# A change to a kernel

A Trainium2 kernel in Tile for eight cores. Each change is traced through the code before it is run; then its result is given, and at the end why.

## The inputs

From the reference program:

~~~python
D_MODEL = 1024
BATCH = 1
SEQ = 128
DEPTH = 2
DEC_BATCH = 1
DEC_SEQ = 512
PAST_LEN = 128
GRID_W = 64
MIX_WIDTH = D_MODEL
A_WIDTH = MIX_WIDTH // 2
A_HEADS = 4
A_DV = A_WIDTH // A_HEADS
A_DK = A_DV
QK = A_HEADS * A_DK
CONV_K = 3
DELTA_CHUNK = 64
B_WIDTH = MIX_WIDTH // 4
B_GROUPS = 4
B_GC = B_WIDTH // B_GROUPS
SGU_CHUNK = 128
C_WIDTH = MIX_WIDTH - A_WIDTH - B_WIDTH
POOL_WINDOWS = (2, 4, 8, 16)
C_GC = C_WIDTH // len(POOL_WINDOWS)
IN_SPLITS = (QK, QK, A_WIDTH, A_WIDTH, 2 * A_HEADS, 2 * A_HEADS, B_WIDTH, B_WIDTH, C_WIDTH)
IN_COLS = sum(IN_SPLITS)
FF_HIDDEN = ((8 * D_MODEL // 3 + 255) // 256) * 256
N_MOD = 6
EPS = 1e-6
kernel_name = 'hybrid_delta_sgu_pool_dit_step'
_first_inputs = setup_float32
_narrow_inputs = setup_float32
~~~

The reference program's inputs, by name, type and shape, before any split over the cores:

~~~text
x_prompt: bfloat16 [1, 128, 1024]
x_sample: bfloat16 [1, 512, 1024]
state_delta: bfloat16 [1, 2, 2, 4, 128, 128]
c: bfloat16 [1, 1024]
c_ctx: bfloat16 [1024]
w_in: bfloat16 [2, 1024, 2832]
conv_w: bfloat16 [2, 3, 1536]
a_log: bfloat16 [2, 2, 4]
dt_bias: bfloat16 [2, 2, 4]
delta_norm_g: bfloat16 [2, 128]
sgu_norm_g: bfloat16 [2, 256]
w_spatial: bfloat16 [2, 4, 128, 128]
b_spatial: bfloat16 [2, 4, 128]
w_pool: bfloat16 [2, 4, 64, 64]
pool_scale: bfloat16 [2, 256]
w_out: bfloat16 [2, 1024, 1024]
norm1_g: bfloat16 [2, 1024]
norm2_g: bfloat16 [2, 1024]
w_mod: bfloat16 [2, 1024, 6144]
b_mod: bfloat16 [2, 6144]
w_gu: bfloat16 [2, 1024, 5632]
w_down: bfloat16 [2, 2816, 1024]
norm_f: bfloat16 [1024]
~~~

## The kernel

This version passes the check below. Parts that the changes do not touch are left out, as marked.

~~~python
import numpy as np
import ml_dtypes
from concourse import mybir, bass
BF = mybir.dt.bfloat16
F32 = mybir.dt.float32
AF = mybir.ActivationFunctionType
ALU = mybir.AluOpType
AX = mybir.AxisListType
# ... lines 9 to 14 stand in the diff
def input_shard_spec():
    a8 = ("core_a", "core_b", "hbm")
    hd = ("core_a", "core_b")
    return {
        "x_prompt": (None, a8, None),
        "x_sample": (None, a8, None),
        "state_delta": (None, None, "hbm", hd, None, None),
        "w_down": (None, a8, None),
        "w_spatial": (None, hd, None, None),
# ... lines 24 to 32 left out
def _consts():
# ... lines 34 to 44 left out
    for g, win in enumerate((2, 4, 8, 16)):
        for which, seg in enumerate((64, 128)):
            for t in range(128):
                s0 = (t // seg) * seg
                p = t - s0
                lo = min(max(p - win // 2, 0), seg)
                hi = min(max(p + win - win // 2, 0), seg)
                pool[g, s0 + lo:s0 + hi, which * 128 + t] += 1.0 / (hi - lo)
# ... lines 53 to 60 left out
def kernel(tc, ins, outs):
    nc = tc.nc
    V, A, G, T, SP = nc.vector, nc.scalar, nc.gpsimd, nc.tensor, nc.sync
# ... lines 64 to 74 left out
    ds = bass.ds
    from contextlib import ExitStack
    with ExitStack() as es:
        P = es.enter_context(tc.sbuf_pool(name="persist", bufs=1))
        W2 = es.enter_context(tc.sbuf_pool(name="work", bufs=2))
        W1 = es.enter_context(tc.sbuf_pool(name="work1", bufs=1))
# ... lines 81 to 83 left out
        def big(nm):
            return PB.tile([128, 1024], F32, name=nm, tag="big")
        def sm(nm):
            return PS.tile([128, 512], F32, name=nm, tag="sm")
        def pt(shape, dt, nm, tag=None):
            return P.tile(shape, dt, name=nm, tag=tag or nm)
        def regs(eng):
            p = eng.partition_id()
            return eng.snap(p), eng.snap(p // 2), eng.snap(p % 2)
        pid, hh, hf = regs(SP)
# ... lines 94 to 99 stand in the diff
        tri = cd[:, 0:128]
        mneg = cd[:, 128:256]
        nm1 = cd[:, 256:384]
        def nml(l):
            return cd[:, 384 + (l - 1) * 64:384 + l * 64]
        poolm = pt([128, 256], BF, "poolm")
        per = pt([128, 4], F32, "per")
        pec = pt([128, 256], F32, "pec")
        dm = pt([128, 2], F32, "dm")
# ... lines 109 to 114 left out
        s0 = pt([128, 2, 128], BF, "s0")
# ... lines 116 to 118 left out
        def act(*a, **kw):
            return chained(lambda: A.activation(*a, **kw))
# ... lines 121 to 128 left out
        def expset():
            chained(lambda: A.preload_act_table_set("natural_log_exp_and_others"))
        def siluset():
            chained(lambda: A.preload_act_table_set("silu_and_others"))
        SP.dma_start(out=stA[0:8, :], in_=ins["c"][0].rearrange("(a b) -> a b", b=128))
        SP.dma_start(out=stA[8:16, :], in_=ins["c_ctx"][:].rearrange("(a b) -> a b", b=128))
        A.dma_start(out=Iw[:], in_=id_d[:, :])
        A.dma_start(out=xl[0:64, :], in_=ins["x_sample"][0])
        A.dma_start(out=xl[64:80, :], in_=ins["x_prompt"][0])
        A.dma_start(out=pec[:], in_=col_d[:, :])
        def load_mod(l, j, gate=None):
# ... lines 140 to 143 left out
            SP.dma_start(out=dst[:], in_=wv[j][:, :, ds(pid * 128, 128)])
            return dst
        bmv = ins["b_mod"][:, :].rearrange("l (j b p) -> (l j) b p", b=8, p=128)
        SP.dma_start(out=stA[16:28, :], in_=bmv[:, ds(pid, 1), :].rearrange("a b p -> a (b p)"))
        G.dma_start(out=stA[28:30, :], in_=ins["norm1_g"][:, :])
        G.dma_start(out=stA[30:32, :], in_=ins["norm2_g"][:, :])
        wm_sc = load_mod(0, 1)
        wm_sh = load_mod(0, 0)
        SP.dma_start(out=per[:], in_=row_d[ds(pid, 1), :, :].rearrange("a p n -> (a p) n"))
        V.memset(stB[:], 1.0)
        cwv = ins["conv_w"][:, :, :].rearrange("l t (c h n) -> (l t) c h n", c=3, h=4)
        for c in range(3):
            SP.dma_start(out=stB[8 + c * 6:14 + c * 6, :], in_=cwv[:, c, ds(hh, 1), :].rearrange("a b n -> a (b n)"))
        SP.dma_start(out=dm[:], in_=dir_d[ds(hf, 1), :, :].rearrange("a p n -> (a p) n"))
        JJ = pt([128, 2, 128], BF, "JJ")
        G.dma_start(out=cd[:], in_=cdir_d[:, :])
        G.dma_start(out=adt[:, 0:2], in_=ins["a_log"][:, :, :].flatten().partition_broadcast(128))
        G.dma_start(out=adt[:, 2:4], in_=ins["dt_bias"][:, :, :].flatten().partition_broadcast(128))
        G.dma_start(out=stB[0:8, :], in_=ins["norm_f"][:].rearrange("(a b) -> a b", b=128))
        G.dma_start(out=stB[26:28, :], in_=ins["delta_norm_g"][:, :])
        G.dma_start(out=stB[28:30, 32:64], in_=ins["pool_scale"][:, :])
        G.dma_start(out=stB[28:30, 96:128], in_=ins["pool_scale"][:, :])
        G.dma_start(out=stB[30:32, :], in_=ins["b_spatial"][:, 0, :])
# ... lines 167 to 169 left out
        V.memset(epc[:], EPS)
        epo = pt([128, 1], F32, "epo")
        V.memset(epo[:], EPS * EPS * 128)
        def wi_load(w, l, which):
# ... lines 174 to 182 left out
            for o, n, c in cols:
                SP.dma_start(out=w[:, :, o:o + n], in_=wv[:, :, c:c + n] if isinstance(c, int) else wv[:, :, ds(c, n)])
# ... lines 185 to 228 left out
        pm = sm("pm0")
# ... lines 230 to 268 left out
        def send(nm, hh_):
            XA = [(pt([128, 4, 512], BF, f"XS{i}{nm}", f"XS{i}"), pt([128, 4, 128], BF, f"XP{i}{nm}", f"XP{i}")) for i in range(2)]
            aps = [[t[:] for t in x] for x in XA]
            with tc.collective(replica_groups=GRP, shared_outs=aps[0] + aps[1], sems=2) as cc:
                incs = []
                for i in range(2):
                    incs.append(sum(cc.remote_dma_broadcast_einops(r8k(XA[i][j]), hh_[i][j][:], remote_sem=cc.sems[i], repeat="R p k f -> S p k R f") for j in range(2)))
# ... lines 276 to 304 left out
        def r8(ap):
            return ap.rearrange("p (r n) -> p r n", r=8)
        def proj(ps, w, c0, c1, XA_, ks=range(8)):
# ... lines 308 to 314 left out
        ep = pt([128, 8, 3, 80], BF, "ep")
        ysd = pt([128, 5, 128], BF, "ysd")
# ... lines 317 to 333 left out
        pv = pt([128, 32], F32, "pv")
# ... lines 335 to 354 left out
        def gate_w(l, w):
            g_ = pt([128, 8, 2], BF, f"gw{l}", "gw")
            v_ = w[:, :, 512:528].rearrange("p k (g i) -> p k g i", i=8)[:, :, :, ds(gi, 1)].rearrange("p k g i -> p k (g i)")
# ... lines 358 to 368 left out
        G.tensor_copy(gate[:], XA[1][1][:, 0, 0:1])
        def after(dst):
            G.tensor_copy(dst, gate[0:dst.shape[0], :])
# ... lines 372 to 376 left out
        G.dma_start(out=sng[:], in_=ins["sgu_norm_g"][:, :].flatten().partition_broadcast(128))
        G.dma_start(out=wsp[:], in_=ins["w_spatial"][:, 0].rearrange("l t s -> t l s"))
        G.dma_start(out=wpl[:], in_=ins["w_pool"][:, 0].rearrange("l c d -> c l d"))
        G.dma_start(out=s0[:], in_=ins["state_delta"][0, :, 0, 0].rearrange("l k e -> k l e"))
        def load_wo(l):
# ... lines 382 to 386 left out
            for d_ in range(2):
                for i_, r0 in enumerate((512, 768)):
                    o_ = d_ * 64 + i_ * 32
                    SP.dma_start(out=b_[o_:o_ + 32], in_=wov[r0:r0 + 256, :].rearrange("(h d p) n -> d p h n", d=2, p=32)[d_])
            SP.dma_start(out=a_[:], in_=wov[0:512, :].rearrange("(r p) n -> p r n", p=128))
            return a_, b_
        def load_ff(l):
            gv = ins["w_gu"][l].rearrange("(k p) n -> p k n", p=128)
            g_ = pt([128, 8, 704], BF, f"wg{l}", "wg")
            d_ = pt([128, 3, 1024], BF, f"wd{l}", "wd")
            after(g_[:, 0, 0:1])
            after(g_[:, 0, 352:353])
            after(d_[:, 0, 0:1])
            after(d_[0:96, 2, 0:1])
            SP.dma_start(out=g_[:, :, 0:352], in_=gv[:, :, ds(pid * 352, 352)])
            SP.dma_start(out=g_[:, :, 352:704], in_=gv[:, :, ds(2816 + pid * 352, 352)])
            SP.dma_start(out=d_[:, 0:2, :], in_=ins["w_down"][l][0:256, :].rearrange("(k p) n -> p k n", p=128))
            SP.dma_start(out=d_[0:96, 2, :], in_=ins["w_down"][l][256:352, :])
            return g_, d_
        def late_consts():
            diags(1)
            sgh = pt([128, 64], F32, "sgh")
            V.tensor_scalar(sgh[:], sng[:], 0.5, None, ALU.mult)
            bsh = pt([128, 2], F32, "bsh")
            V.tensor_scalar(bsh[:], pv[:, 30:32], 0.5, None, ALU.mult)
            pws = sm("pws")
            for l in range(2):
                T.matmul(pws[:, l * 128:(l + 1) * 128], lhsT=wsp[:, l, :], rhs=I, start=True, stop=True)
            wsT = pt([128, 2, 128], BF, "wsT")
            V.tensor_copy(wsT[:], pws[:, 0:256].rearrange("p (l n) -> p l n", l=2))
            wp2 = pt([64, 2, 128], BF, "wp2")
            V.memset(wp2[:], 0.0)
            for d_ in range(2):
                V.tensor_scalar(wp2[:, :, d_ * 64 + 32:d_ * 64 + 64], wpl[:], dm[0:64, d_:d_ + 1], None, ALU.mult)
            return sgh, bsh, wsT, wp2
# ... lines 422 to 427 left out
        GR = ((0, 3), (3, 5))
        a2a = dict(rearrange="R p S f -> S p R f")
        gather = dict(repeat="R p f -> S p R f")
        def mods(l, pm, o):
            modmm(pm, o * 2, slabs[l * 4 + o])
        def mods_out(l, pm):
            n, b0 = (4, 0) if l == 0 else (6, 4)
            m = pt([128, n, 2], F32, f"ml{l}")
            V.tensor_tensor(m[:], pm[:, 0:2 * n].rearrange("p (a s) -> p a s", s=2), mb_[:, b0:b0 + n].unsqueeze(2).to_broadcast([128, n, 2]), ALU.add)
            V.tensor_tensor(m[:], m[:], mg_[:, b0:b0 + n].unsqueeze(2).to_broadcast([128, n, 2]), ALU.mult)
            ML_ = pt([128, 8, 2 * n], F32, f"ML{l}")
            return ML_[:], m[:].rearrange("p a b -> p (a b)"), gather
        def mixer(l, w, gw, XA_):
# ... lines 441 to 446 stand in the diff
            def sel_a(c, ps, parts=(0, 1)):
                if c not in qts:
                    qts[c] = W2.tile([128, 640], BF, name="qt", tag="qt")
                for i in parts:
                    o, n = ((0, 512), (512, 128))[i]
                    A.activation(qts[c][:, o:o + n], ps[:, o:o + n], AF.Identity, scale=dm[:, 0:1])
            def sel_v(c, ps, parts=(0, 1)):
                for i in parts:
                    if i == 0:
                        V.scalar_tensor_tensor(qf[c][:, 1:513], ps[:, 511::-1], dm[:, 1:2], qts[c][:, 0:512], ALU.mult, ALU.add)
                    else:
                        V.scalar_tensor_tensor(qf[c][:, 515:643], ps[:, 639:511:-1], dm[:, 1:2], qts[c][:, 512:640], ALU.mult, ALU.add)
            def conv_feat(c, pc, tps=range(3)):
                for tp_ in tps:
                    D = dg[:, l * 9 + c * 3 + tp_, :]
                    T.matmul(pc[:, 0:512], lhsT=D, rhs=qf[c][:, tp_:tp_ + 512], start=(tp_ == 0), stop=(tp_ == 2))
                    T.matmul(pc[:, 512:640], lhsT=D, rhs=qf[c][:, 514 + tp_:514 + tp_ + 128], start=(tp_ == 0), stop=(tp_ == 2))
            def conv_tok(c, pc, t):
                o = t * 128 if t < 4 else 514
                for tp_ in range(3):
                    T.matmul(pc[:, t * 128:(t + 1) * 128], lhsT=qf[c][:, o + tp_:o + tp_ + 128], rhs=dg[:, l * 9 + c * 3 + tp_, :],
                             start=(tp_ == 0), stop=(tp_ == 2))
            def pj(ps, c, k0, k1):
                proj(ps, w, c * 128, c * 128 + 128, XA_, range(k0, k1))
# ... lines 471 to 476 stand in the diff
            sel_v(1, psk, (0,))
            sel_a(1, psk, (1,))
            pgt = sm("pgt")
            for t in range(5):
                for k in range(8):
                    T.matmul(pgt[:, t * 2:t * 2 + 2], lhsT=lhx(t, k), rhs=gw[:, k, :], start=(k == 0), stop=(k == 7))
            gt = W2.tile([128, 2, 5], F32, name="gt", tag="gt")
            V.tensor_tensor(gt[:], pgt[:, 0:10].rearrange("p (t g) -> p g t", g=2), dtb[:, l, :].unsqueeze(2).to_broadcast([128, 2, 5]), ALU.add)
            ab = W2.tile([128, 2, 5], F32, name="ab", tag="ab")
            V.scalar_tensor_tensor(ab[:], gt[:], -1.0, gt[:], ALU.mult, ALU.max)
            sel_v(1, psk, (1,))
            act(ab[:], ab[:], AF.Exp, scale=-1.0)
            act(ab[:], ab[:], AF.Ln, bias=1.0)
            siluset()
            psq = big("psq")
            pj(psq, 0, 0, 5)
            V.scalar_tensor_tensor(ab[:], gt[:], 0.0, ab[:], ALU.max, ALU.add)
            V.tensor_tensor(ab[:], ab[:], cfc[:, l, :].unsqueeze(2).to_broadcast([128, 2, 5]), ALU.mult)
            hl_ = W2.tile([128, 2, 2, 5], BF, name="hl", tag="hl")
            V.tensor_copy(hl_[:, 0], ab[:])
            V.tensor_tensor(hl_[:, 1], ab[:], hl_[:, 0], ALU.subtract)
            pc = big("pcf")
            conv_feat(1, pc)
            kc = pt([128, 640], BF, "kc")
            act(kc[:], pc[:, 0:640], AF.Silu)
            expset()
            hlv = hl_[:].rearrange("p h c t -> p (h c) t")
            pgf = sm("pgf")
            for t0, t1 in ((0, 4), (4, 5)):
                for r_ in range(2):
                    sl = hlv[:, :, t0:t1]
                    T.matmul(pgf[:, 0:20].rearrange("p (a t) -> p a t", t=5)[:, :, t0:t1], lhsT=JJ[:, r_, :], rhs=sl[:, :, ::-1] if r_ else sl,
                             start=(r_ == 0), stop=(r_ == 1))
            gf4 = pgf[:, 0:20].rearrange("p (h c t) -> p h c t", h=2, c=2)
            ghl = W2.tile([128, 2, 5], BF, name="ghl", tag="ghl")
            V.tensor_copy(ghl[:], gf4[:, :, 1, :])
            lb = W2.tile([128, 2, 5], F32, name="lb", tag="lb")
            V.tensor_copy(lb[:], gf4[:, :, 0, :])
            V.tensor_tensor(lb[:, 0], lb[:, 0], lb[:, 1], ALU.add)
            pj(psq, 0, 5, 8)
            pgc = sm("pgc")
# ... lines 518 to 521 left out
            gcs = W2.tile([128, 2, 5], F32, name="gcs", tag="gcs")
            V.tensor_copy(gcs[:], pgc[:, 0:10].rearrange("p (a t) -> p a t", t=5))
            ex = W2.tile([128, 3, 5], F32, name="ex", tag="ex")
            V.tensor_tensor(ex[:, 1, :], gcs[:, 1], gcs[:, 0], ALU.subtract)
            sqk = W1.tile([128, 640], BF, name="sqk", tag="sqk")
            V.tensor_tensor(sqk[:], kc[:], kc[:], ALU.mult)
            qraw = W1.tile([128, 640], BF, name="qraw", tag="qraw")
            V.tensor_copy(qraw[:], psq[:, 0:640])
            pEs = [sm("pEA"), sm("pEB")]
# ... lines 531 to 534 left out
            def decay_mm(g):
                u0, u1 = GR[g]
                T.matmul(u5(pEs[g][:, 0:(u1 - u0) * 128]), lhsT=I, rhs=mneg.unsqueeze(1).to_broadcast([128, u1 - u0, 128]), start=True, stop=False)
                for u in range(u0, u1):
                    for hl in range(2):
                        T.matmul(cu(pEs, u), lhsT=ghl[:, hl, u:u + 1].to_broadcast([128, 128]), rhs=tri, start=False, stop=(hl == 1 and u == u1 - 1))
            decay_mm(0)
            pn = sm("pn")
# ... lines 543 to 545 left out
            pkT = big("pkT")
            for t in range(5):
                T.matmul(pkT[:, t * 128:(t + 1) * 128], lhsT=kc[:, t * 128:(t + 1) * 128], rhs=I, start=True, stop=True)
            lnn = W2.tile([128, 5], F32, name="lnn", tag="lnn")
            lcj = W2.tile([128, 2, 5], F32, name="lcj", tag="lcj")
            act(lnn[:], pn[:, 0:5], AF.Ln, bias=epc[:, 0:1])
            V.tensor_tensor(lcj[:, 0], lb[:, 0, :], lnn[:], ALU.subtract)
            V.tensor_tensor(lcj[:, 1], lcj[:, 0], gcs[:, 0], ALU.subtract)
            V.tensor_tensor(ex[:, 1, :], ex[:, 1, :], lcj[:, 0], ALU.add)
            dec = pt([128, 5, 128], BF, "dec")
            for t in range(5):
                act(dec[:, t, :], cu(pEs, t), AF.Exp, bias=lcj[:, 1, t:t + 1])
            ktm = pt([128, 5, 128], BF, "ktm")
            V.tensor_copy(ktm[:], u5(pkT[:, 0:640]))
            pkk = [sm("pkA"), sm("pkB")]
# ... lines 561 to 563 left out
            psv = big("psv")
            pj(psv, 2, 0, 3)
            pG = sm("pG")
            for u in range(4):
                for hl in range(2):
                    T.matmul(pG[:, u * 128:(u + 1) * 128], lhsT=ghl[:, hl, u:u + 1].to_broadcast([128, 128]), rhs=tri, start=(hl == 0), stop=(hl == 1))
            act(ex[:, 0, :], gcs[:, 0], AF.Exp)
            act(ex[:, 1, :], ex[:, 1, :], AF.Exp)
            act(ex[:, 2, :], gcs[:, 1], AF.Exp)
            rn0 = W2.tile([128, 5], F32, name="rn0", tag="rn0")
            act(rn0[:], lnn[:], AF.Exp, scale=0.5)
            eg = pt([128, 512], BF, "eg")
            act(eg[:], pG[:], AF.Exp)
            siluset()
            X = pt([128, 5, 128], BF, "X")
            U = pt([128, 5, 128], BF, "U")
            TT = pt([128, 5, 128], BF, "TT")
            for g, (u0, u1) in enumerate(GR):
                V.tensor_tensor(U[:, u0:u1], u5(pkk[g][:, 0:(u1 - u0) * 128]), dec[:, u0:u1], ALU.mult)
            for u0, u1 in GR:
                V.tensor_tensor(X[:, u0:u1], U[:, u0:u1], nm1.unsqueeze(1).to_broadcast([128, u1 - u0, 128]), ALU.mult)
            pj(psv, 2, 3, 6)
            tA = [sm("tA"), sm("tB")]
            for g, (u0, u1) in enumerate(GR):
                for t in range(u0, u1):
                    T.matmul(cu(tA, t), lhsT=X[:, t, :], rhs=I, start=True, stop=False)
                    T.matmul(cu(tA, t), lhsT=I, rhs=I, start=False, stop=True)
            pj(psv, 2, 6, 8)
            for g, (u0, u1) in enumerate(GR):
                V.tensor_copy(TT[:, u0:u1], u5(tA[g][:, 0:(u1 - u0) * 128]))
            for g, (u0, u1) in enumerate(GR):
                V.tensor_tensor(X[:, u0:u1], X[:, u0:u1], I.unsqueeze(1).to_broadcast([128, u1 - u0, 128]), ALU.add)
            Kt = pt([128, 4, 128], BF, "Kt")
            kd = pt([128, 5, 128], BF, "kd")
            G.tensor_tensor(Kt[:], ktm[:, 0:4, :], ex[:, 0, 0:4].unsqueeze(2).to_broadcast([128, 4, 128]), ALU.mult)
            G.tensor_tensor(kd[:], ktm[:], ex[:, 1, :].unsqueeze(2).to_broadcast([128, 5, 128]), ALU.mult)
            for o, n, f0, f1 in ((1, 512, 511, None), (515, 128, 639, 511)):
                q0 = W1.tile([128, n], BF, name=f"q0{n}", tag=f"q0{n}")
                G.tensor_scalar(q0[:], qraw[:, o - 1 if n == 512 else 512:640 if n == 128 else 512], dm[:, 0:1], None, ALU.mult)
                q1 = W1.tile([128, n], BF, name=f"q1{n}", tag=f"q1{n}")
                G.tensor_scalar(q1[:], qraw[:, f0:f1:-1], dm[:, 1:2], None, ALU.mult)
                G.tensor_tensor(qf[0][:, o:o + n], q0[:], q1[:], ALU.add)
            res = {}
            g1 = W1.tile([128, 5, 96], F32, name="g1", tag="g1")
            th = W1.tile([128, 5, 96], F32, name="th", tag="th")
            s2 = W1.tile([128, 5, 64], F32, name="s2", tag="s2")
            gl = pt([128, 5, 96], F32, "gl")
            vn = W1.tile([128, 5, 32], BF, name="vn", tag="vn")
            vtm0 = pt([128, 5, 128], BF, "vtm0")
            vtm = pt([128, 5, 128], BF, "vtm")
            Am = pt([128, 3, 128], BF, "Am")
            def tk(t):
                o = t * 160 if t < 3 else 512 + (t - 3) * 160
                return res["ptk"][:, o:o + 160]
            def tok(t, k0, k1):
                if t == 0 and k0 == 0:
                    res["ptk"] = big("ptk")
                for k in range(k0, k1):
                    T.matmul(tk(t), lhsT=lhx(t, k), rhs=w[:, k, 528:688], start=(k == 0), stop=(k == 7))
            def tok_out(t0, t1):
                o = t0 * 160 if t0 < 3 else 512 + (t0 - 3) * 160
                A.copy(tm[:, t0:t1, :], res["ptk"][:, o:o + (t1 - t0) * 160].rearrange("p (t c) -> p t c", c=160))
            def v_conv(t):
                if t == 0:
                    res["pcv"] = big("pcv")
                conv_tok(2, res["pcv"], t)
            def v_silu():
                act(vtm0[:], u5(res["pcv"][:, 0:640]), AF.Silu)
                G.tensor_tensor(vtm[:], vtm0[:], rn0[:].unsqueeze(2).to_broadcast([128, 5, 128]), ALU.mult)
            def selv(i):
                o, n = ((0, 256), (256, 256), (512, 128))[i]
                if i < 2:
                    V.scalar_tensor_tensor(qf[2][:, 1 + o:1 + o + n], psv[:, 511 - o:(511 - o - n if o == 0 else None):-1], dm[:, 1:2], qts[2][:, o:o + n], ALU.mult, ALU.add)
                else:
                    sel_v(2, psv, (1,))
            def gelu_sq(t0, t1):
                A.activation(g1[:, t0:t1], tm[:, t0:t1, 0:96], AF.Square, scale=0.044715 ** 0.5)
            def gelu_arg(t0, t1):
                V.scalar_tensor_tensor(g1[:, t0:t1], g1[:, t0:t1], 1.0, tm[:, t0:t1, 0:96], ALU.add, ALU.mult)
            def gelu_tanh(t0, t1):
                act(th[:, t0:t1], g1[:, t0:t1], AF.Tanh, scale=0.7978845608028654)
            def gelu_out(t0, t1):
# ... lines 646 to 657 stand in the diff
                res["ppb"] = ppb
            def cross_mm():
                res["pA"] = sm("pA")
                for t in range(3):
                    T.matmul(res["pA"][:, t * 128:(t + 1) * 128], lhsT=kc[:, (t + 1) * 128:(t + 2) * 128], rhs=kc[:, t * 128:(t + 1) * 128], start=True, stop=True)
            def cross_out():
# ... lines 664 to 675 stand in the diff
                    f()
            def hcs(tl, b, sel, u0, u1):
                return tl[:, u0:u1].rearrange("p u (g two b) -> p u g two b", two=2, b=b)[:, :, :, sel, :]
            def hc1(tl, u, b, sel):
                return tl[:, u, :].rearrange("p (g two b) -> p g two b", two=2, b=b)[:, :, sel, :]
            for lv in range(1, 7):
                b = 1 << lv
                ng = 64 // b
                h_ = Hn[lv - 1]
                def pvw(ps, g, o):
                    u0, u1 = GR[g]
                    return ps[:, o:o + (u1 - u0) * 64].rearrange("p (u g b) -> p u g b", u=u1 - u0, b=b)
# ... lines 688 to 691 left out
                for g, (u0, u1) in enumerate(GR):
                    for u in range(u0, u1):
                        T.matmul(pv1(tA[g], g, 0, u), lhsT=U[:, u, :], rhs=hc1(TT, u, b, 0), start=True, stop=True)
                    V.tensor_tensor(hcs(h_, b, 0, u0, u1), pvw(tA[g], g, 0),
                                    nml(lv).rearrange("p (g b) -> p g b", b=b).unsqueeze(1).to_broadcast([128, u1 - u0, ng, b]), ALU.mult)
                    if lv < 6:
                        pT2.append(sm("pT2"))
                        T.matmul(pvw(pT2[g], g, 0), lhsT=I, rhs=hcs(TT, b, 0, u0, u1), start=True, stop=True)
                run(f1, lv)
                run(d1, lv)
                for g, (u0, u1) in enumerate(GR):
                    if lv < 6:
                        for u in range(u0, u1):
                            T.matmul(pv1(pT2[g], g, 0, u), lhsT=X[:, u, :], rhs=hc1(h_, u, b, 0), start=False, stop=True, skip_group_check=True)
                        A.copy(hcs(TT, b, 0, u0, u1), pvw(pT2[g], g, 0))
                    for u in range(u0, u1):
                        T.matmul(pv1(tA[g], g, 192, u), lhsT=h_[:, u, :], rhs=hc1(X, u, b, 1), start=True, stop=True)
                    V.tensor_tensor(hcs(X, b, 1, u0, u1), hcs(X, b, 1, u0, u1), pvw(tA[g], g, 192), ALU.add)
                run(e, lv)
                run(d2, lv)
                run(f2, lv)
                if lv == 5:
                    cross_mm()
# ... lines 715 to 807 stand in the diff
                T.matmul(oreg[i], lhsT=Ss[i], rhs=qd[:, i * 128:(i + 1) * 128], start=True, stop=False)
                T.matmul(oreg[i], lhsT=vts[i][:], rhs=qkd[:, i, :], start=False, stop=True)
            op = pt([128, 8, 80], BF, "op")
            opv = op[:, :, 0:64].rearrange("p (u r) n -> p u r n", r=2)
            otp = W1.tile([128, 128], BF, name="otp", tag="otp")
            otA = W1.tile([128, 256], BF, name="otA", tag="otA")
            otB = W1.tile([128, 256], BF, name="otB", tag="otB")
            def flip(ps, nat, u_lo, u_hi):
                rev = ps[:, 255::-1]
                for j, u in enumerate((u_lo, u_hi)):
                    V.scalar_tensor_tensor(opv[:, u], rev[:, j * 128:(j + 1) * 128].rearrange("p (r n) -> p r n", r=2), dm[:, 1:2],
# ... lines 819 to 851 stand in the diff
            for t in range(5):
                acc(pY[:, t * 128:(t + 1) * 128], ysd[:, t, :], I)
# ... lines 854 to 859 stand in the diff
            if l == 0:
                items.append(mitem)
            else:
                sta = pt([128, 8, 256], BF, "sta", "dp0")
                items.append((sta[:], stp[:].rearrange("p l e -> p (l e)"), gather))
            xchgs_each(items)
            pwm = sm("pwm")
            for _ in range(NMID):
                T.matmul(pwm[:], lhsT=I, rhs=zer[:], start=True, stop=True)
            if l == 0:
                MLs[0] = mitem[0]
            gcol = full(MLs[0][:, :, 0:2] if l == 0 else MLs[1][:, :, 4:6], "gf", W2)
            if l == 1:
                for l_ in range(2):
                    for d_ in range(2):
                        SP.dma_start(out=outs[2][0, l_, d_].rearrange("h k e -> k h e"),
                                     in_=sta[:].rearrange("p (h d) f -> p h d f", d=2)[:, :, d_, l_ * 128:(l_ + 1) * 128])
            eav = EA[:].rearrange("p (h d) n -> p h d n", d=2)
            oav = OA[:].rearrange("p (h d) n -> p h d n", d=2)
            po = sm("po")
# ... lines 880 to 897 stand in the diff
                    T.matmul(blk(pmx, f), lhsT=wo[1][:, h_, f * 128:(f + 1) * 128], rhs=eb[:, h_, :], start=(f % 4 == 0 and h_ == 0), stop=True, skip_group_check=True)
            for f in range(8):
                for h_ in range(4):
                    acc(blk(pmx, f), wo[0][:, h_, f * 128:(f + 1) * 128], yh[:, h_, :])
            add_x(gcol, [half(pmx, 0), half(pmx, 1)])
        def ffn(XA_, wgd_, gc):
            g_, d_ = wgd_
            acts = []
            for j, (c0, n) in enumerate(((0, 128), (128, 128), (256, 96))):
                pg = big("pg")
                pu = big("pu")
                if j == 0:
                    for ks in (range(4), range(4, 8)):
                        proj(pg, g_, c0, c0 + n, XA_, ks)
                        proj(pu, g_, 352 + c0, 352 + c0 + n, XA_, ks)
                else:
                    proj(pg, g_, c0, c0 + n, XA_)
                    proj(pu, g_, 352 + c0, 352 + c0 + n, XA_)
                sg = W2.tile([128, 640], BF, name="sg", tag="sg")
                act(sg[0:n, :], pg[0:n, 0:640], AF.Silu)
# ... lines 918 to 920 left out
            expset()
            drs = []
            for h_ in range(2):
                dp = pt([128, 8, 320], BF, f"dp{h_}")
                for q_ in range(4):
                    f = h_ * 4 + q_
                    pdn = big("pdn")
                    for k, (ac, n) in enumerate(acts):
                        T.matmul(pdn[:, 0:512], lhsT=d_[0:n, k, f * 128:(f + 1) * 128], rhs=ac[0:n, 0:512], start=(k == 0), stop=(k == 2))
                        T.matmul(pdn[:, 512:640], lhsT=d_[0:n, k, f * 128:(f + 1) * 128], rhs=ac[0:n, 512:640], start=(k == 0), stop=(k == 2))
                    o0 = q_ * 80
                    if q_ % 2 == 0:
                        A.activation(dp[:, :, o0:o0 + 64], r8(pdn[:, 0:512]), AF.Identity, scale=gc[:, f, 0:1])
                        V.tensor_scalar(dp[:, :, o0 + 64:o0 + 80], r8(pdn[:, 512:640]), gc[:, f, 1:2], None, ALU.mult)
                    else:
                        V.tensor_scalar(dp[:, :, o0:o0 + 64], r8(pdn[:, 0:512]), gc[:, f, 0:1], None, ALU.mult)
                        A.activation(dp[:, :, o0 + 64:o0 + 80], r8(pdn[:, 512:640]), AF.Identity, scale=gc[:, f, 1:2])
                dr = pt([128, 8, 320], BF, f"dr{h_}", f"XS{h_}")
                xchg(dr[:], dp[:], rearrange="R p S f -> S p R f")
# ... lines 940 to 944 left out
            for h_ in range(2):
                s_ = slice(h_ * 4, h_ * 4 + 4)
                V.tensor_tensor(xf[:, s_, :], xf[:, s_, :], half(psu, h_), ALU.add)
        MLs = [None, None]
        late = None
        for l in range(2):
            if l == 0:
                late = late_consts()
# ... lines 953 to 957 left out
            if l == 0:
                G.tensor_copy(gate[:], XA[1][1][:, 0, 0:1])
# ... lines 960 to 966 left out
            if l == 0:
                pm = sm("pm2")
                for o_ in range(6):
                    mods(1, pm, o_)
                mitem = mods_out(1, pm)
                xchgs_each([mitem])
                MLs[1] = mitem[0]
            ffn(XA, wgd, M[:, :, o + 4:o + 6])
            if l == 0:
# ... lines 976 to 978 left out
                G.tensor_copy(gate[:], XA[1][1][:, 0, 0:1])
                wgd = load_ff(1)
        xa = W1.tile([128, 8, 80], BF, name="xb", tag="xb")
        for h_ in range(2):
            k_ = slice(h_ * 4, h_ * 4 + 4)
            V.tensor_tensor(xa[:, k_], xf[:, k_], pv[:, h_ * 4:h_ * 4 + 4].unsqueeze(2).to_broadcast([128, 4, 80]), ALU.mult)
# ... lines 985 to 1009 left out
~~~

## The check

Each version is built for the chip and then run in the instruction-level simulator with its race detector on. The run must end, and the outputs must be finite and agree with the reference within bounds. A version can fail by a data race, a semaphore race, a deadlock, NaN or inf, wrong values, a read of memory that it has not written, or a refusal by the build. The simulator fills memory that was never written with NaN and refuses most reads of bytes that still belong to an earlier tile. Tile gives a tile its slot at its first write; tiles of one tag take their slots in the order in which the code first writes them, while other ready work may be reordered; a deadlock over slots is found when the kernel is built. The race detector takes semaphore waits and drains, with what follows from them, as order. Queue order serves between TensorE's matmuls and transposes, except in the row-tile case below; on another engine it does not order a compute instruction's write after an earlier compute instruction's read, whatever the distance. It also counts as data races, when nothing orders them, two engines on one PSUM bank and 32-partition quadrant, reads included; two matmuls from different row tiles of one tiling mode into one bank and quadrant; and two Pool instructions in which different Q7 cores both read or both write the same 16 partitions, the cores being counted from each operand's start partition. A wait on an engine's compute instruction covers its earlier compute instructions. Most reads of SBUF or PSUM bytes last written under another tensor's name are refused, padding included.

## Change 1, to the kernel above

~~~diff
--- before.py
+++ after.py
@@ -9,6 +9,7 @@
 GRP = [list(range(8))]
 EPS = 1e-6
 NEG = -30000.0
+QE = 0.128
 NSLAB = 10
 NMID = 6
 NWARM = 8
@@ -94,6 +95,8 @@
         oth = SP.snap(hh * 2 + (1 - hf))
         vp = V.partition_id()
         gi = V.snap((vp % 2) * 4 + vp // 2)
+        vhf = V.snap(vp % 2)
+        vq = V.snap(vp // 4)
         Iw = pt([128, 128], BF, "Iw")
         I = Iw[:]
         cd = pt([128, 768], BF, "cd")
@@ -441,6 +444,7 @@
             with tc.manual_schedule(engines={mybir.EngineType.PE, mybir.EngineType.Activation, mybir.EngineType.DVE}):
                 return mixer_body(l, w, gw, XA_)
         def mixer_body(l, w, gw, XA_):
+            sgh, bsh, wsT, wp2 = late
             def u5(ap):
                 return ap.rearrange("p (u n) -> p u n", n=128)
             qts = {}
@@ -471,6 +475,10 @@
             def lhx(t, k):
                 return xs(XA_, k)[:, t * 128:(t + 1) * 128] if t < 4 else xp(XA_, k)
             tm = pt([128, 5, 160], F32, "tm")
+            xz = pt([128, 8, 320], BF, "xz", "dp0")
+            for i in range(2):
+                V.tensor_copy(xz[:, i * 4:i * 4 + 4, 0:256], XA_[i][0][:, :, ds(vhf * 256, 256)])
+                V.tensor_copy(xz[:, i * 4:i * 4 + 4, 256:320], XA_[i][1][:, :, ds(vhf * 64, 64)])
             psk = big("psk")
             pj(psk, 1, 0, 8)
             sel_a(1, psk, (0,))
@@ -646,12 +654,28 @@
                 V.scalar_tensor_tensor(gl[:, t0:t1], th[:, t0:t1], 1.0, tm[:, t0:t1, 0:96], ALU.add, ALU.mult)
             def gelu_s2(t0, t1):
                 A.activation(s2[:, t0:t1], gl[:, t0:t1, 0:64], AF.Square)
+            gls = W1.tile([128, 5, 32], F32, name="gls", tag="gls")
+            glm = W1.tile([128, 5, 2, 32], F32, name="glm", tag="glm")
+            def sgu_pre(t0, t1):
+                n = t1 - t0
+                G.tensor_tensor(gls[:, t0:t1], gl[:, t0:t1, 0:32], sgh[:, l * 32:(l + 1) * 32].unsqueeze(1).to_broadcast([128, n, 32]), ALU.mult)
+                for d_ in range(2):
+                    G.tensor_scalar(glm[:, t0:t1, d_], gl[:, t0:t1, 64:96], dm[:, d_:d_ + 1], None, ALU.mult)
             def sgu_norm():
                 rv = W2.tile([128, 5], F32, name="rv", tag="rv")
                 V.tensor_reduce(rv[:], s2[:], axis=AX.X, op=ALU.add)
                 V.tensor_scalar(rv[:], rv[:], 1.0 / 64, 4 * EPS, ALU.mult, ALU.add)
                 G.tensor_tensor(rv[:], rv[:], mhalf[:], ALU.pow)
-                G.tensor_tensor(vn[:], gl[:, :, 0:32], rv[:].unsqueeze(2).to_broadcast([128, 5, 32]), ALU.mult)
+                G.tensor_tensor(vn[:], gls[:], rv[:].unsqueeze(2).to_broadcast([128, 5, 32]), ALU.mult)
+            def z_mm(k0, k1):
+                if k0 == 0:
+                    res["psz"] = big("psz")
+                for k in range(k0, k1):
+                    T.matmul(res["psz"][:, 0:320], lhsT=w[:, k, 384:512], rhs=xz[:, k, :], start=(k == 0), stop=(k == 7))
+            def z_out():
+                for lo, n, o in ((0, 64, 0), (64, 16, 256)):
+                    act(ep[:, :, 0, lo:lo + n].rearrange("p (a r) n -> p a r n", a=2),
+                        res["psz"][:, o:o + 4 * n].rearrange("p (r n) -> p r n", r=4).unsqueeze(1).to_broadcast([128, 2, 4, n]), AF.Silu)
             def pool_in():
                 ppb = W1.tile([128, 5, 64], BF, name="ppb", tag="ppb")
                 G.tensor_copy(ppb[:], tm[:, :, 96:160])
@@ -664,12 +688,12 @@
                 for t in range(3):
                     A.activation(Am[:, t, :], res["pA"][:, t * 128:(t + 1) * 128], AF.Identity, scale=ex[:, 0, t + 1:t + 2])
             L = lambda f, *a: (lambda: f(*a))
-            f1 = {1: [L(tok, 0, 0, 4)], 2: [L(tok, 1, 0, 4)], 3: [L(tok, 2, 0, 4)], 4: [L(tok, 3, 0, 4)], 5: [L(v_conv, 2), L(v_conv, 3)], 6: [L(tok, 4, 0, 4)]}
-            f2 = {1: [L(tok, 0, 4, 8)], 2: [L(tok, 1, 4, 8)], 3: [L(tok, 2, 4, 8), L(tok_out, 0, 3)], 4: [L(tok, 3, 4, 8), L(v_conv, 0), L(v_conv, 1)],
-                  5: [L(v_conv, 4), v_silu], 6: [L(tok, 4, 4, 8), L(tok_out, 3, 5), pool_in]}
-            e = {1: [], 2: [], 3: [], 4: [L(gelu_sq, 0, 3)], 5: [L(gelu_tanh, 0, 3)], 6: [L(gelu_s2, 0, 3)]}
-            d1 = {1: [], 2: [L(selv, 1)], 3: [], 4: [], 5: [], 6: []}
-            d2 = {1: [L(selv, 0)], 2: [L(selv, 2)], 3: [], 4: [L(gelu_arg, 0, 3)], 5: [L(gelu_out, 0, 3)], 6: []}
+            f1 = {1: [L(tok, 0, 0, 4)], 2: [L(tok, 1, 0, 4)], 3: [L(tok, 2, 0, 4)], 4: [L(tok, 3, 2, 8)], 5: [L(v_conv, 0), L(v_conv, 1), L(v_conv, 2)], 6: [L(z_mm, 0, 3)]}
+            f2 = {1: [L(tok, 0, 4, 8)], 2: [L(tok, 1, 4, 8)], 3: [L(tok, 2, 4, 8), L(tok_out, 0, 3), L(tok, 3, 0, 2)], 4: [L(tok, 4, 0, 8), L(tok_out, 3, 5), pool_in],
+                  5: [L(v_conv, 3), L(v_conv, 4), v_silu], 6: []}
+            e = {1: [], 2: [], 3: [], 4: [L(gelu_sq, 0, 3)], 5: [L(gelu_tanh, 0, 3), L(gelu_sq, 3, 5)], 6: [L(gelu_tanh, 3, 5), L(gelu_s2, 0, 3)]}
+            d1 = {1: [], 2: [L(selv, 1)], 3: [], 4: [], 5: [], 6: [L(gelu_arg, 3, 5)]}
+            d2 = {1: [L(selv, 0)], 2: [L(selv, 2)], 3: [], 4: [L(gelu_arg, 0, 3)], 5: [L(gelu_out, 0, 3), L(sgu_pre, 0, 3)], 6: []}
             sel_a(2, psv)
             def run(d, lv):
                 for f in d[lv]:
@@ -715,93 +739,94 @@
                     cross_out()
             def acc(o, lhsT, rhs):
                 return T.matmul(o, lhsT=lhsT, rhs=rhs, start=False, stop=True, skip_group_check=True)
-            sgh, bsh, wsT, wp2 = late
+            nx1 = W2.tile([128, 5], F32, name="nx1", tag="nx1")
+            G.tensor_scalar(nx1[:], ex[:, 1, :], -1.0, None, ALU.mult)
+            S = s0[:, l, :]
+            pw = sm("pw")
+            for t in range(4):
+                T.matmul(pw[:, t * 128:(t + 1) * 128], lhsT=Kt[:, t, :], rhs=X[:, t, :], start=True, stop=True)
+            wTa = pt([128, 4, 128], BF, "wTa")
+            V.tensor_scalar(wTa[:, 0, :], pw[:, 0:128], -1.0, None, ALU.mult)
+            def wta(t):
+                V.tensor_scalar(wTa[:, t, :], pw[:, t * 128:(t + 1) * 128], ex[:, 2, t - 1:t], -1.0, ALU.mult, ALU.mult)
+            wta(1)
+            pzt = sm("pzt")
+            def pz(i):
+                return pzt[:, i * 128:(i + 1) * 128]
+            T.matmul(pz(0), lhsT=X[:, 0, :], rhs=vtm[:, 0, :], start=True, stop=True, skip_group_check=True)
+            for i in range(1, 4):
+                acc(pz(i), X[:, i, :], vtm[:, i, :])
             pK = sm("pK")
             for t in range(3):
                 T.matmul(pK[:, t * 128:(t + 1) * 128], lhsT=Am[:, t, :], rhs=X[:, t + 1, :], start=True, stop=True)
-            pw = sm("pw")
-            for t in range(4):
-                T.matmul(pw[:, t * 128:(t + 1) * 128], lhsT=Kt[:, t, :], rhs=X[:, t, :], start=True, stop=True)
-            nx1 = W2.tile([128, 5], F32, name="nx1", tag="nx1")
-            G.tensor_scalar(nx1[:], ex[:, 1, :], -1.0, None, ALU.mult)
-            wTa = pt([128, 4, 128], BF, "wTa")
-            V.tensor_scalar(wTa[:, 0, :], pw[:, 0:128], -1.0, None, ALU.mult)
-            for t in range(1, 4):
-                V.tensor_scalar(wTa[:, t, :], pw[:, t * 128:(t + 1) * 128], ex[:, 2, t - 1:t], -1.0, ALU.mult, ALU.mult)
+            acc(pz(0), wTa[:, 0, :], S)
             Gm = pt([128, 3, 128], BF, "Gm")
             for t in range(3):
                 A.activation(Gm[:, t, :], pK[:, t * 128:(t + 1) * 128], AF.Identity, scale=nx1[:, t:t + 1])
-            pzt = sm("pzt")
-            def pz(i):
-                return pzt[:, i * 128:(i + 1) * 128]
-            S = s0[:, l, :]
-            T.matmul(pz(0), lhsT=X[:, 0, :], rhs=vtm[:, 0, :], start=True, stop=True, skip_group_check=True)
-            for i in range(1, 4):
-                acc(pz(i), X[:, i, :], vtm[:, i, :])
-            gelu_sq(3, 5)
-            gelu_arg(3, 5)
-            gelu_tanh(3, 5)
-            pcq = big("pcq")
-            conv_feat(0, pcq, (0,))
-            acc(pz(0), wTa[:, 0, :], S)
-            acc(pz(1), wTa[:, 1, :], S)
-            conv_feat(0, pcq, (1, 2))
-            qc = pt([128, 640], BF, "qc")
-            act(qc[:], pcq[:, 0:640], AF.Silu)
-            A.activation(ep[:, :, 2, 0:64], r8(qc[:, 0:512]), AF.Square, scale=(EPS * 128 * 128) ** 0.5)
-            A.activation(ep[:, :, 2, 64:80], r8(qc[:, 512:640]), AF.Square, scale=(EPS * 128 * 128) ** 0.5)
-            psz = big("psz")
-            qkd = pt([128, 5, 128], BF, "qkd")
-            qd = pt([128, 512], BF, "qd")
-            vtp = W2.tile([128, 128], BF, name="vtp", tag="vtp")
-            sg1 = W1.tile([128, 5, 32], F32, name="sg1", tag="sg1")
-            ys = W1.tile([128, 5, 32], BF, name="ys", tag="ys")
             Ss = [S]
             vts = []
-            def step(i):
+            def vstep(i):
                 vt = pt([128, 128], BF, f"vt{i}")
                 V.tensor_copy(vt[:], pz(i))
                 vts.append(vt)
-                if i < 3:
-                    acc(pz(i + 1), Gm[:, i, :], vt[:])
-                    pS = sm("pS")
-                    T.matmul(pS[:, 0:128], lhsT=kd[:, i, :], rhs=vt[:], start=True, stop=True)
-                    return pS
+            def gstep(i):
+                acc(pz(i + 1), Gm[:, i, :], vts[i][:])
+                pS = sm("pS")
+                T.matmul(pS[:, 0:128], lhsT=kd[:, i, :], rhs=vts[i][:], start=True, stop=True)
+                return pS
             def state(i, pS):
                 Sn = pt([128, 128], BF, f"S{i}")
                 V.scalar_tensor_tensor(Sn[:], Ss[i], ex[:, 2, i:i + 1], pS[:, 0:128], ALU.mult, ALU.add)
                 Ss.append(Sn[:])
-                if i < 2:
-                    acc(pz(i + 2), wTa[:, i + 2, :], Sn[:])
-            pS = step(0)
+            vstep(0)
+            acc(pz(1), wTa[:, 1, :], S)
+            pcq = big("pcq")
+            conv_feat(0, pcq, (0,))
+            pS = gstep(0)
+            wta(2)
+            wta(3)
+            gelu_out(3, 5)
+            gelu_s2(3, 5)
+            conv_feat(0, pcq, (1,))
+            vstep(1)
+            state(0, pS)
+            sgu_pre(3, 5)
+            sgu_norm()
             pp = sm("pp")
             T.matmul(pp[:, 0:128], lhsT=X[:, 4, :], rhs=vtm[:, 4, :], start=True, stop=True)
-            pj(psz, 3, 0, 2)
-            state(0, pS)
-            gelu_out(3, 5)
-            gelu_s2(3, 5)
-            pS = step(1)
-            V.tensor_copy(vtp[:], pp[:, 0:128])
-            sgu_norm()
+            pS = gstep(1)
+            acc(pz(2), wTa[:, 2, :], Ss[1])
+            conv_feat(0, pcq, (2,))
+            qc = pt([128, 640], BF, "qc")
+            act(qc[:], pcq[:, 0:640], AF.Silu)
+            vtp = W2.tile([128, 128], BF, name="vtp", tag="vtp")
+            A.copy(vtp[:], pp[:, 0:128])
+            vstep(2)
+            state(1, pS)
+            z_mm(3, 6)
+            pS = gstep(2)
+            acc(pz(3), wTa[:, 3, :], Ss[2])
+            z_mm(6, 8)
+            z_out()
+            G.tensor_tensor(ep[:, :, 2, 0:64], r8(qc[:, 0:512]), r8(qc[:, 0:512]), ALU.mult)
+            G.tensor_tensor(ep[:, :, 2, 64:80], r8(qc[:, 512:640]), r8(qc[:, 512:640]), ALU.mult)
+            vstep(3)
+            state(2, pS)
+            qd = pt([128, 512], BF, "qd")
+            V.tensor_tensor(qd[:], qc[:, 0:512], eg[:], ALU.mult)
             pkq = big("pkq")
+            qkd = pt([128, 5, 128], BF, "qkd")
             for t in range(5):
                 T.matmul(pkq[:, t * 128:(t + 1) * 128], lhsT=kc[:, t * 128:(t + 1) * 128], rhs=qc[:, t * 128:(t + 1) * 128], start=True, stop=True)
-            pj(psz, 3, 2, 4)
-            state(1, pS)
-            pS = step(2)
-            V.tensor_tensor(qkd[:], u5(pkq[:, 0:640]), dec[:], ALU.mult)
-            G.tensor_tensor(qd[:], qc[:, 0:512], eg[:], ALU.mult)
-            pj(psz, 3, 4, 8)
-            state(2, pS)
-            step(3)
-            zs = W1.tile([128, 640], BF, name="zs", tag="zs")
-            act(zs[:], psz[:, 0:640], AF.Silu)
-            G.tensor_scalar(ep[:, :, 0, 0:64], r8(zs[:, 0:512]), pv[:, 26 + l:27 + l], None, ALU.mult)
-            G.tensor_scalar(ep[:, :, 0, 64:80], r8(zs[:, 512:640]), pv[:, 26 + l:27 + l], None, ALU.mult)
+            for u0, u1 in ((0, 3), (3, 5)):
+                V.tensor_tensor(qkd[:, u0:u1], u5(pkq[:, u0 * 128:u1 * 128]), dec[:, u0:u1], ALU.mult)
             ppl = big("ppl")
             for t in range(5):
                 T.matmul(ppl[0:64, t * 128:(t + 1) * 128], lhsT=res["ppb"][:, t, :], rhs=poolm[:, (0 if t < 4 else 128):(128 if t < 4 else 256)], start=True, stop=True)
             pd = W1.tile([64, 640], BF, name="pd", tag="pd")
+            A.copy(pd[:], ppl[0:64, 0:640])
+            psg = sm("psg")
+            T.matmul(psg[:, 0:160].rearrange("p (t c) -> p t c", t=5), lhsT=wsT[:, l, :], rhs=vn[:], start=True, stop=True)
             poA = sm("poA")
             oreg = {1: poA[:, 0:128], 2: poA[:, 128:256]}
             def o_mm(i):
@@ -819,33 +844,22 @@
                                            nat[:, j * 128:(j + 1) * 128].rearrange("p (r n) -> p r n", r=2), ALU.mult, ALU.add)
             o_mm(1)
             o_mm(2)
-            A.activation(otA[:], poA[:, 0:256], AF.Identity, scale=dm[:, 0:1])
             poB = sm("poB")
             oreg.update({0: poB[:, 0:128], 3: poB[:, 128:256]})
             o_mm(0)
             o_mm(3)
-            A.activation(otB[:], poB[:, 0:256], AF.Identity, scale=dm[:, 0:1])
-            A.copy(pd[:], ppl[0:64, 0:640])
-            flip(poA, otA, 1, 2)
-            flip(poB, otB, 0, 3)
             pSp = sm("pSp")
             T.matmul(pSp[:, 0:128], lhsT=vtp[:], rhs=qkd[:, 4, :], start=True, stop=True)
             T.matmul(pSp[:, 128:256], lhsT=kd[:, 4, :], rhs=vtp[:], start=True, stop=True)
+            A.activation(otA[:], poA[:, 0:256], AF.Identity, scale=dm[:, 0:1])
+            A.activation(otB[:], poB[:, 0:256], AF.Identity, scale=dm[:, 0:1])
             A.activation(otp[:], pSp[:, 0:128], AF.Identity, scale=dm[:, 0:1])
+            for d_ in range(2):
+                V.scalar_tensor_tensor(ysd[:, :, d_ * 64:d_ * 64 + 32], psg[:, 0:160].rearrange("p (t c) -> p t c", t=5), bsh[:, l:l + 1], glm[:, :, d_], ALU.add, ALU.mult)
+            flip(poA, otA, 1, 2)
+            flip(poB, otB, 0, 3)
             V.scalar_tensor_tensor(op[:, :, 64:80], pSp[:, 127::-1].rearrange("p (r n) -> p r n", n=16), dm[:, 1:2],
                                    otp[:].rearrange("p (r n) -> p r n", n=16), ALU.mult, ALU.add)
-            psg = sm("psg")
-            T.matmul(psg[:, 0:160].rearrange("p (t c) -> p t c", t=5), lhsT=wsT[:, l, :], rhs=vn[:], start=True, stop=True)
-            V.tensor_tensor(sg1[:], psg[:, 0:160].rearrange("p (t c) -> p t c", t=5), sgh[:, l * 32:(l + 1) * 32].unsqueeze(1).to_broadcast([128, 5, 32]), ALU.mult)
-            V.scalar_tensor_tensor(ys[:], sg1[:], bsh[:, l:l + 1], gl[:, :, 64:96], ALU.add, ALU.mult)
-            for d_ in range(2):
-                V.tensor_scalar(ysd[:, :, d_ * 64:d_ * 64 + 32], ys[:], dm[:, d_:d_ + 1], None, ALU.mult)
-            expset()
-            if l == 0:
-                pm = sm("pm1")
-                for o in range(4):
-                    mods(0, pm, o)
-                mitem = mods_out(0, pm)
             pY = big("pY")
             T.matmul(pY[:, 0:512], lhsT=wp2[:, l, :], rhs=pd[:, 0:512], start=True, stop=True, skip_group_check=True)
             T.matmul(pY[:, 512:640], lhsT=wp2[:, l, :], rhs=pd[:, 512:640], start=True, stop=True, skip_group_check=True)
@@ -854,6 +868,12 @@
             A.activation(ep[:, :, 1, 0:64], r8(pY[:, 0:512]), AF.Identity, scale=pv[:, 28 + l:29 + l])
             A.activation(ep[:, :, 1, 64:80], r8(pY[:, 512:640]), AF.Identity, scale=pv[:, 28 + l:29 + l])
             A.copy(stp[:, l, :], pSp[:, 128:256])
+            expset()
+            if l == 0:
+                pm = sm("pm1")
+                for o in range(4):
+                    mods(0, pm, o)
+                mitem = mods_out(0, pm)
             EA = pt([128, 8, 240], BF, "EA")
             OA = pt([128, 8, 80], BF, "OA")
             items = [(OA[:], op[:], a2a), (EA[:], ep[:].rearrange("p s a n -> p s (a n)"), a2a)]
@@ -880,18 +900,18 @@
             os_ = W1.tile([128, 4, 80], BF, name="os", tag="os")
             V.tensor_tensor(os_[:], oav[:, :, 0, :], oav[:, :, 1, :], ALU.add)
             so = W1.tile([128, 4, 80], BF, name="so", tag="so")
-            A.activation(so[:], os_[:], AF.Square)
+            A.activation(so[:], os_[:], AF.Square, scale=1.0 / QE)
             T.matmul(po[:, 0:320], lhsT=ones[:], rhs=so[:].rearrange("p h n -> p (h n)"), start=True, stop=False, skip_group_check=True)
             T.matmul(po[:, 0:320].rearrange("p (h n) -> p h n", h=4), lhsT=ones[:], rhs=eav[:, :, 0, 160:240], start=False, stop=True, skip_group_check=True)
             eb = W1.tile([128, 4, 80], BF, name="eb", tag="eb")
             V.tensor_tensor(eb[:], eav[:, :, 0, 80:160], eav[:, :, 1, 80:160], ALU.add)
             ro = W1.tile([128, 4, 80], F32, name="ro", tag="ro")
-            act(ro[:], po[:, 0:320].rearrange("p (h n) -> p h n", h=4), AF.Ln, bias=epo[:, 0:1], scale=1.0 / 128)
+            act(ro[:], po[:, 0:320].rearrange("p (h n) -> p h n", h=4), AF.Ln, bias=epo[:, 0:1], scale=QE * QE / 128)
             act(ro[:], ro[:], AF.Exp, scale=-0.5)
             og = W1.tile([128, 4, 80], F32, name="og", tag="og")
-            V.tensor_tensor(og[:], os_[:], eav[:, :, 0, 0:80], ALU.mult)
+            V.tensor_tensor(og[:].unsqueeze(2), os_[:].unsqueeze(2), eav[:, :, ds(vq, 1), 0:80], ALU.mult)
             yh = W1.tile([128, 4, 80], BF, name="yh", tag="yh")
-            V.tensor_tensor(yh[:], og[:], ro[:], ALU.mult)
+            V.scalar_tensor_tensor(yh[:], og[:], pv[:, 26 + l:27 + l], ro[:], ALU.mult, ALU.mult)
             pmx = pair("pmx")
             for f in range(8):
                 for h_ in range(4):
~~~

### Trace

1. The hunks in order.
 - `QE = 0.128` is added.
 - V registers `vhf` and `vq` are added.
 - The unpacking of `late` moves to the top of `mixer_body`.
 - `xz` [128,8,320] BF, tag "dp0", is filled by four V copies.
 - `gls`, `glm`, `sgu_pre`, `z_mm` and `z_out` are added, and `vn` reads `gls`.
 - The level tables `f1`, `f2`, `e`, `d1`, `d2` are re-timed.
 - The tail is reordered: `pw`, `pzt`, `pK`, `pcq`, `pS`, `pp`, `pkq`, `ppl`, `psg`, `poA`, `poB`, `pSp`.
 - `expset` and `mods` move after `stp`; `zs`, `sg1`, `ys` go.
 - The output norm gets QE scales, the `vq` slice and a gain in `yh`.

2. Registers. With eight cores `vp` is 0..7, so `vhf` is 0 or 1 and `vq` is 0 or 1. `ds(vhf * 256, 256)` ends at 512 at most, inside `XS`'s 512. `ds(vhf * 64, 64)` ends at 128, inside `XP`. `ds(vq, 1)` indexes d, of size 2. Every user is a V instruction and the registers were snapped on V, so the engine matches.

3. Is the half-token z routed rightly? A core with half hf = p % 2 computes tokens hf*256..hf*256+255, which are destinations 4hf..4hf+3 at 64 each. `z_out` broadcasts these four blocks over a = 0, 1, so ep slot S = a*4 + r holds block r of the sender's own half. Receiver S needs the sender with d = S // 4, and `eav` is split "p (h d) n" with d = p % 2. `vq = vp // 4` picks exactly that. For S = 0 it is d = 0, r = 0; for S = 5 it is d = 1, r = 1, token 256+64 = 320 = 5*64; for S = 7 it is d = 1, r = 3. The prompt has columns 256..319 as four 16s, consistent. Both halves carry a valid finite value, and only the right one is read.

4. Operand shapes. `og`, `os_` with `unsqueeze(2)` and the slice are all [128,4,1,80]: three free dims, SBUF, partition 0. The `z_out` input is [128,2,4,n] with step 0 on a, and the output is the same shape over stride 240. These are legal for ScalarE, with a PSUM read and an SBUF write.

5. `xz` bytes. For i = 0 and 1, columns 0:256 and 256:320 of k rows 0..3 and 4..7 are written: all 2560 elements, before `z_mm` reads `xz[:, k, :]`. Tag "dp0" has one slot. Its first writers run xz(0), dp0(0), xz(1), sta, dp0(1). Each predecessor has its last reader earlier in program order: xz(1) is last read by `z_mm(6, 8)`, and `sta` arrives with `xchgs_each(items)` after it.
 Could a peer write `sta` while this core's PE still reads `xz`? `sta` is a collective output whose slot must first be released here, and `dr` in the XS tag already lands remotely on bytes that PE has just read. The exchange body is left out, so this rests on that allocation route.

6. Level tables. Within a level the order is f1, d1, e, d2, f2. `tok(2, 4, 8)` then `tok_out(0, 3)` read bank 0 of ptk (0..479), while `tok(3, 0, 2)` writes from 512, which is bank 1. `tok(3, 2, 8)` finishes at f1[4]; `tok(4, 0, 8)` at f2[4] starts by clearing bank 1's bits only after tok 3 is complete. The data stays, as the Trainium skill's PSUM page says that `first_mm` clears bits and not data. `tok_out(3, 5)` follows, then `gelu_sq(3, 5)` at e[5], `gelu_arg(3, 5)` at d1[6], `gelu_tanh(3, 5)` at e[6], `gelu_out(3, 5)` in the tail. `gelu_out(0, 3)` precedes `sgu_pre(0, 3)`. The chain is complete, and `pool_in` comes after both `tok_out`s.

7. Big slots. The pool's count is on an unprinted line; suppose the tightest useful case, two. psv is last read at d2[2] (`selv, 2`), ptk by `tok_out(3, 5)` at f2[4]. pcv starts at f1[5] in psv's slot. psz starts at f1[6] in ptk's. pcq follows `v_silu`, so it takes pcv's while psz stays open. pkq comes after `act(qc[:]...)` and `z_out()`; ppl takes the other slot. pY waits on `qkd` or `pd`. There is no cycle in this order.

8. Small slots, supposing four. pw, pzt, pK are open, then pS0. pp follows `wta(3)` (V, earlier in its order) and `Gm` (ACT), so at least one slot is freed. pS1 and pS2 follow `state`. In the tail psg, poA, poB, pSp are open together: four, with pzt freed by `vstep(3)` and pS2 by `state(2, pS)`, neither of which waits for any later PE tile. pm1 comes after pY and needs a reader such as `flip` done, which needs only earlier PE work. It closes under that count.

9. Does the three-engine fixed order cycle? V's `vstep(1)` needs PE's `acc(pz(1), wTa[:, 1, :], S)` and `gstep(0)`, both earlier on PE. `gstep(0)` needs vt0 and Gm 0. `acc(pz(2), wTa[:, 2, :], Ss[1])` needs `state(0)`, which V issues before `sgu_norm`. `sgu_norm` needs ACT's `gelu_s2(3, 5)`, ahead of qc on ACT, needing `gelu_out(3, 5)`, ahead on V. `vstep(2)` then needs `gstep(1)`. PE's `pkq` needs qc, which needs the three taps of `pcq`, earlier on PE. Each edge points back.

10. Recurrence values. `pz(0)` with start=True clears the bank, so pz(1..3) overwrite on first write. Then pz1 gains wTa1·S and Gm0·vt0; pz2 Gm1·vt1 and wTa2·Ss[1]; pz3 Gm2·vt2 and wTa3·Ss[2], each before its `vstep`. `Ss` ends with four entries, as `o_mm(3)` needs. The sums equal the old ones.

11. Algebra of the rest. EPS*128*128 = 0.016384 = 0.128². Now po = Σos²/QE² + Σq², times QE²/128, which gives the former argument. The gain `pv[:, 26 + l]` per partition moves from z to `yh`. `sgh` varies over columns, so it commutes with the token-mixing `wsT` product; `glm` carries dm. All match.

12. Pool work: `sgu_pre`, the q squares and `nx1` are SBUF only and start at partition 0, so cores match. All of `gls` and `glm` is written by ranges 0:3 and 3:5 before `vn` and `ysd` read. SBUF change: +640 +1280 −640 −320 −1280 = −320 bytes.

13. Activation sets. With `expset` after `stp`, the Silu in `z_out` and qc and the Tanh stay under the silu set; Ln and Exp of `ro` come after `expset`. Identity and Copy are filler in every set.

14. Weighing. No fault is established. The riskiest new access is the `eav[:, :, ds(vq, 1), 0:80]` read paired with the broadcast in `z_out`, closed by `vq = V.snap(vp // 4)`. After it comes the reuse of "dp0" by `xz` and `sta`. The unprinted slot counts leave some risk of deadlock. The forecast is a pass.

Verdict before the run: it passes the check (chance of passing: 77 in 100).

### Result

The version passed the check.

## Why change 1 passed

A near version read memory that it had not written, or went out of bounds:

~~~text
concourse.bass_interp.WorkerFailure: Worker process crashed during simulation: 1 (exit code 1), 2 (exit code 1), 3 (exit code 1), 4 (exit code 1), 5 (exit code 1), 6 (exit code 1), 7 (exit code 1), 8 (exit code 1)
Worker 1 raised RuntimeError: Attempt to read data for sbuf tensor gls_687 (id: 122) accessed memory that's partially uninitialized
(The other workers' errors are in this exception's `raised`, and on stderr.)
~~~

From that version to this one:

~~~diff
--- before.py
+++ after.py
@@ -791,6 +791,6 @@
             vstep(1)
             state(0, pS)
+            sgu_pre(3, 5)
             sgu_norm()
-            sgu_pre(3, 5)
             pp = sm("pp")
             T.matmul(pp[:, 0:128], lhsT=X[:, 4, :], rhs=vtm[:, 4, :], start=True, stop=True)
~~~

The change makes `vn` read a new intermediate: `G.tensor_tensor(vn[:], gls[:], rv[:]...)` reads all five token rows of `gls`. Those rows are written in two pieces. `L(sgu_pre, 0, 3)` at the end of `d2[5]` fills rows 0 to 2, and `sgu_pre(3, 5)` in the tail fills rows 3 and 4.

What keeps the version right is that `sgu_pre(3, 5)` stands just above `sgu_norm()`. Its own input is ready too: `gelu_out(3, 5)` is written earlier in the tail and fills `gl[:, 3:5]`.

The near version only swaps these two lines. `sgu_norm` then reads `gls[:]` when rows 0 to 2 alone have been written. Its message says "sbuf tensor gls_687 ... accessed memory that's partially uninitialized", which fits two missing rows of five. Tile takes dependencies from accesses in the order in which the code writes them, so a write traced after the read cannot be made to precede it; it only becomes a later write that waits. `gls` has its own tag in `W1`, so in that version nothing else had filled the rows when a worker stopped; the message does not name the mixer layer, but `l == 0` runs these lines first.

The deciding rule, that most reads of never-written bytes are refused, as the read of `gls` was, comes from the check and the message.

On a chip. No chip run of this version is shown, and a pass in the simulator leaves that open.

The trace in hindsight. The forecast was right. Step 12 decided the matter: all of `gls` "is written by ranges 0:3 and 3:5 before `vn` and `ysd` read". It gives the order without quoting the tail line `sgu_pre(3, 5)` above `sgu_norm()`. Step 14 named `ds(vq, 1)` as the riskiest access instead. Step 12's SBUF count holds: 640 + 1280 - 640 - 320 - 1280 = -320 bytes.

Step 6 words `tok(2, 4, 8)` as a read of bank 0 of ptk, where it is a write. Steps 7 and 8 assumed two and four PSUM slots, and step 5 rested on the left-out exchange body. The pass settles, for the build and simulator, the doubts about slot deadlock and about reuse of "dp0" by `xz` and `sta`.

To carry over. When a change reads a whole tile that pieces fill at scattered places, list every piece and check that each write stands above the first full read, since Tile orders by the order of the code.
